# A change to a kernel

A Trainium2 kernel in Tile. Each change is traced through the code before it is run; then its result is given, and at the end why.

## The inputs

From the reference program:

~~~python
D_MODEL = 1024
BATCH = 1
SEQ = 256
DEPTH = 2
D_MIX = D_MODEL
D_RG = D_MIX // 2
RG_BLOCKS = 8
RG_BLOCK_W = D_RG // RG_BLOCKS
CONV_W = 4
RG_C = 8.0
GLA_HEADS = 4
GLA_VD = D_MIX - D_RG
GLA_KD = GLA_VD // 2
GLA_DK = GLA_KD // GLA_HEADS
GLA_DV = GLA_VD // GLA_HEADS
GLA_RANK = 16
GLA_TAU = 16.0
GLA_CHUNK = 64
D_IN = 2 * D_RG + 2 * GLA_KD + 2 * GLA_VD + GLA_RANK
D_FF = 2816
N_EXPERTS = 8
TOP_K = 2
N_DENSE = (DEPTH + 1) // 2
N_MOE = DEPTH // 2
EPS = 1e-6
CHUNK = 64
Q_BLOCK = 128
MLA_HEADS = 8
Q_LORA = 384
KV_LORA = 256
QK_NOPE = 64
QK_ROPE = 32
V_HEAD = 64
ROPE_THETA = 10000.0
MLSTM_HEADS = 8
MLSTM_HEAD_DIM = 64
MLSTM_W = MLSTM_HEADS * MLSTM_HEAD_DIM
MLSTM_CONV = 4
FFN_CONV = 3
MLA_W = MLA_HEADS * V_HEAD
IN_SIZES = (Q_LORA, KV_LORA, QK_ROPE,
            MLSTM_W, MLSTM_W, MLSTM_W, MLSTM_W,
            MLSTM_HEADS, MLSTM_HEADS,
            D_MODEL, D_MODEL)
IN_COLS = sum(IN_SIZES)
_drawn_inputs = setup_inputs
def setup_inputs(seed=0):
    out = dict(first_inputs(seed))
    for name, value in second_inputs(seed + 1).items():
        if name != "x":
            out[name + "_2"] = value
    return out
def setup_inputs(seed=0):
    import zlib
    import numpy as np
    out = dict(_drawn_inputs(seed))
    spreads = {}
    factors = {'rg_conv_b': 4.186,
     'rg_ba': 8.0,
     'rg_bx': 8.0,
     'gla_bg': 3.702,
     'gla_norm_g': 3.716,
     'norm_mix_w_2': 8.0,
     'q_norm_w_2': 8.0,
     'kv_norm_w_2': 8.0,
     'mlstm_conv_b_2': 64.0,
     'mlstm_head_norm_w_2': 8.0,
     'norm_ffn_w_2': 5.994,
     'ffn_conv_b_2': 6.382,
     'final_norm_w_2': 8.128}
    for name, (base, spread) in spreads.items():
        noise = np.random.default_rng([zlib.crc32(name.encode()), seed]).standard_normal(out[name].shape)
        drawn = base * np.exp(spread * noise) if base else spread * noise
        out[name] = __import__('jax').numpy.asarray(drawn.astype(out[name].dtype))
    for name, factor in factors.items():
        out[name] = (out[name] * factor).astype(out[name].dtype)
    return out
~~~

## The kernel

This version passes the check below. Parts that the changes do not touch are left out, as marked.

~~~python
from contextlib import ExitStack
import numpy as np
import concourse.bass as bass
from concourse import mybir
F32 = mybir.dt.float32
F32R = mybir.dt.float32r
I32 = mybir.dt.int32
U32 = mybir.dt.uint32
AF = mybir.ActivationFunctionType
ALU = mybir.AluOpType
AX = mybir.AxisListType
PSUM = bass.MemoryType.PSUM
P = 128
D = 1024
S = 256
KC = 8
EPS = 1e-6
DFF = 2816
NEXP = 8
# ... lines 20 to 25 left out
def constants():
    blocks, off = [], 0
    def put(name, a):
        nonlocal off
        full = np.zeros((P, a.shape[1]), np.float32)
        full[: a.shape[0]] = a
        CONST_COLS[name] = (off, a.shape[1])
        off += a.shape[1]
        blocks.append(full)
    i = np.arange(P)
    put("ident", np.eye(P))
    put("ones", np.ones((P, P)))
    put("lower", (i[:, None] < i[None, :]).astype(np.float32))
    same = (i[:, None] // 64) == (i[None, :] // 64)
# ... lines 40 to 46 stand in the diff
    g1 = np.zeros((32, P))
    g2 = np.zeros((32, P))
    for r in range(32):
        g1[r, 64 + r] = 1.0
        g1[r, 96 + swap[r]] = 1.0
        g2[r, 64 + swap[r]] = 1.0
        g2[r, 96 + r] = 1.0
    put("perm1", g1)
    put("perm2", g2)
    inv = (np.float32(10000.0) ** (-np.arange(16, dtype=np.float32) / np.float32(16)))[i % 16]
    put("inv", inv[:, None])
    first = (i % 32) < 16
    put("sgn_q", np.where(first, 1.0, -1.0)[:, None])
    put("sgn_k", np.where((i < 96) == first, -1.0, 1.0)[:, None])
    return np.concatenate(blocks, 1).astype(np.float32)
constants()
NCONST = sum(n for _, n in CONST_COLS.values())
class Kern:
    KP = 2
    def __init__(self, tc, A, out, ctx, dbg=None):
        self.tc, self.nc, self.A, self.out, self.ctx = tc, tc.nc, A, out, ctx
        self.dbg = dbg or {}
        pool = lambda name, **kw: ctx.enter_context(tc.tile_pool(name=name, **kw))
        self.cp = pool("const", bufs=1)
        self.wp = pool("wts", bufs=6)
        self.xp = pool("acts", bufs=1)
        self.ps = pool("psum", bufs=4, space=PSUM)
        self.uid = 0
        self.extra, self.turn = None, 0
    def nm(self, s):
        self.uid += 1
        return f"{s}_{self.uid}"
    def t(self, pool, shape, tag, dt=F32, bufs=None):
        kw = {} if bufs is None else {"bufs": bufs}
        return pool.tile(list(shape), dt, tag=tag, name=self.nm(tag), **kw)
    def bank(self, tag="mm", shape=(P, 512)):
        return self.ps.tile(list(shape), F32, tag=tag, name=self.nm(tag))
# ... lines 84 to 92 left out
    def stage(self, shape):
        if self.extra:
# ... lines 95 to 97 left out
            if self.turn < NEXTRA + NNRM:
                return self.scr(shape)
        return self.t(self.wp, shape, "ws", bufs=5)
    def wload(self, src, kc, n):
# ... lines 102 to 105 left out
        self.nc.sync.dma_start(out=f, in_=src.rearrange("(k p) n -> p k n", p=P))
        self.nc.scalar.copy(h, f)
        self.nc.vector.tensor_tensor(l, f, h, ALU.subtract)
        return h, l
    def pieces(self, src, nk, c0, n):
        k = 0
        while k < nk:
            kc = min(self.KP * 512 // n, nk - k)
            h, l = self.wload(src[k * P:(k + kc) * P, c0:c0 + n], kc, n)
# ... lines 115 to 117 left out
    def mm3(self, out, a, b, start, stop):
        mm = self.nc.tensor.matmul
        mm(out, lhsT=a[0], rhs=b[0], start=start, stop=False)
        mm(out, lhsT=a[0], rhs=b[1], start=False, stop=False)
        mm(out, lhsT=a[1], rhs=b[0], start=False, stop=stop)
    def wstat(self, src, c0, n, hT, nk=KC, tag="mm"):
        nt = n // P
        banks = [self.bank(tag, (P, 2, S)) for _ in range((nt + 1) // 2)]
        for k, wh, wl in self.pieces(src, nk, c0, n):
            for c in range(nt):
                cs = slice(c * P, (c + 1) * P)
                last = k == nk - 1 and (c % 2 == 1 or c == nt - 1)
                self.mm3(banks[c // 2][:, c % 2], (wh[:, cs], wl[:, cs]),
                         (hT[0][:, k, :], hT[1][:, k, :]), k == 0 and c % 2 == 0, last)
        return banks
    def xstat(self, src, c0, n, hT, nk=KC, tag="mm"):
        banks = [self.bank(tag) for _ in range(2)]
        for k, wh, wl in self.pieces(src, nk, c0, n):
            for t in range(2):
                ts = slice(t * P, (t + 1) * P)
                self.mm3(banks[t][:, :n], (hT[0][:, k, ts], hT[1][:, k, ts]), (wh, wl), k == 0, k == nk - 1)
        return banks
    def split(self, h, l, src):
        self.nc.scalar.copy(h, src)
        self.nc.vector.tensor_tensor(l, src, h, ALU.subtract)
    def split_scaled(self, h, l, src, w):
        self.nc.scalar.activation(h, src, AF.Copy, scale=w)
        self.nc.vector.scalar_tensor_tensor(l, src, w, h, op0=ALU.mult, op1=ALU.subtract)
    def transpose(self, out, in_):
        n = in_.shape[0]
        self.nc.tensor.transpose(out, in_, self.ident[:n, :n])
    def setup(self):
# ... lines 150 to 153 left out
        self.ones = self.c["ones"]
        self.nhalf = self.t(self.cp, (P, 8), "nhalf")
# ... lines 156 to 163 left out
        def columns(specs, tag, eng, pre=None):
# ... lines 165 to 181 left out
        v2 = lambda ap: ap.rearrange("t (r p) -> (t r) p", p=P)
# ... lines 183 to 187 left out
        self.XT = self.t(self.xp, (P, KC, S), "XT")
        def load_x():
# ... lines 190 to 197 left out
            for b in range(4):
# ... lines 199 to 203 left out
                nc.scalar.copy(self.XT[:, 2 * b:2 * b + 2], ps)
        self.load_x = load_x
        def soon():
            specs = []
            for i in range(2):
# ... lines 209 to 211 left out
                specs.append((("rg_conv_w", i), v2(A["rg_conv_w"][i]), 16))
# ... lines 213 to 218 left out
        self.rw = self.t(self.cp, (P, KC, NEXP), "rw")
        def later():
            nc.gpsimd.dma_start(out=self.rw, in_=A["router_w"][0].rearrange("(k p) e -> p k e", p=P))
            specs = []
            for i in range(2):
# ... lines 224 to 226 left out
                specs.append((("mlstm_conv_w_2", i), v2(A["mlstm_conv_w_2"][i]), 32))
# ... lines 228 to 236 left out
    def scr(self, shape, dt=F32):
        return self.t(self.xp, shape, "nrm", dt, 6)
    def softplus8(self, pool, lam):
# ... lines 240 to 242 left out
        z, w, w2, acc, m, r = tmp
        nc.scalar.activation(z, lam, AF.Abs)
        nc.scalar.activation(z, z, AF.Exp, scale=-1.0)
# ... lines 246 to 248 left out
        nc.vector.tensor_tensor(w2, w, w, ALU.mult)
        nc.vector.memset(acc, 1.0 / 17)
        for d in (15, 13, 11, 9, 7, 5, 3, 1):
            nc.vector.tensor_tensor(acc, acc, w2, ALU.mult)
# ... lines 253 to 255 left out
        nc.vector.tensor_scalar(acc, acc, 2.0, None, op0=ALU.mult)
        nc.vector.tensor_tensor(acc, acc, m, ALU.add)
        res = self.t(self.cp, (P, n), self.nm("sp8"))
        nc.vector.tensor_scalar(res, acc, 8.0, None, op0=ALU.mult)
        return res
    def ada_unit(self, i, grp):
# ... lines 262 to 264 left out
        acc = self.t(self.xp, (P, D), "ada", bufs=2)
        for k in range(KC):
            f = self.t(self.wp, (P, D), "ws", bufs=5)
            nc.sync.dma_start(out=f, in_=w[k * P:(k + 1) * P, grp * D:(grp + 1) * D])
# ... lines 269 to 277 left out
    def ada_finish(self):
        if self.ada_open is None:
            return
        nc = self.nc
        i, grp, acc = self.ada_open
        self.ada_open = None
        li = i % 2
        ps = self.bank("mm")
# ... lines 286 to 288 left out
        m = self.modcol(i, grp)
# ... lines 290 to 299 left out
        self.ada_finish()
    def modcol(self, i, grp):
        return self.mod[i][:, grp * 8:grp * 8 + 8]
    def need(self, i, *grps):
        while not {(i, g) for g in grps} <= self.ada_done:
            next(self.ada_it, None)
        if self.ada_open is not None and self.ada_open[:2] in {(i, g) for g in grps}:
            self.ada_finish()
    def rstd(self, ss, n, count, tag="rstd"):
        nc = self.nc
        v = self.t(self.xp, (P, n), tag + "v", bufs=4)
        nc.vector.tensor_scalar(v, ss, 1.0 / count, EPS, op0=ALU.mult, op1=ALU.add)
# ... lines 312 to 328 stand in the diff
    def bcast_rstd(self, ss, count):
        return self.bcast(self.rstd(ss, 2, count, tag="rstd2"))
    def bcast(self, r):
        nc = self.nc
        ps = self.bank("mm")
        for t in range(2):
            nc.tensor.matmul(ps[:, t * P:(t + 1) * P], lhsT=r[:, t:t + 1].to_broadcast([P, P]), rhs=self.ident,
                             start=(t == 0), stop=(t == 1))
        return ps[:, :S]
    def double_norm(self, g, gsc):
        nc = self.nc
        w = self.t(self.cp, (P, KC, 2), "onesg")
        nc.vector.memset(w[:, :, 0], 1.0)
        nc.vector.tensor_tensor(w[:, :, 1], g, g, ALU.mult)
        gg = self.t(self.cp, (P, KC), "gscg")
        nc.vector.tensor_tensor(gg, g, gsc, ALU.mult)
        ps = self.bank("mm", (P, 2, 2))
        for k in range(KC):
            sq = self.t(self.xp, (P, S), "sq", bufs=3)
            nc.scalar.activation(sq, self.XT[:, k], AF.Square)
# ... lines 349 to 360 stand in the diff
                nc.vector.scalar_tensor_tensor(self.XT[:, k], self.XT[:, k], g[:, k:k + 1], rb1, op0=ALU.mult, op1=ALU.mult)
        return gg, rb2, apply
    def norm_mod(self, sh, gsc, only_f=False, rb=None):
        nc = self.nc
        rb = self.token_rstd() if rb is None else rb
        if not only_f:
            h = self.t(self.xp, (P, KC, S), "hTh", F32R)
            l = self.t(self.xp, (P, KC, S), "hTl", F32R)
        fs = []
        for q in range(2):
            f = self.scr((P, 4, S))
            for j in range(4):
                k = q * 4 + j
                nc.vector.scalar_tensor_tensor(f[:, j], self.XT[:, k], gsc[:, k:k + 1], rb, op0=ALU.mult, op1=ALU.mult)
                if only_f:
                    nc.scalar.activation(f[:, j], f[:, j], AF.Identity, bias=sh[:, k:k + 1])
                else:
                    nc.scalar.activation(h[:, k], f[:, j], AF.Identity, bias=sh[:, k:k + 1])
                    nc.vector.scalar_tensor_tensor(l[:, k], f[:, j], sh[:, k:k + 1], h[:, k], op0=ALU.add, op1=ALU.subtract)
            fs.append(f)
        return fs if only_f else (h, l)
    def residual(self, acc, gate):
        for k in range(KC):
            self.nc.vector.scalar_tensor_tensor(self.XT[:, k], acc[k // 2][:, k % 2], gate[:, k:k + 1], self.XT[:, k],
                                                op0=ALU.mult, op1=ALU.add)
    def final_norm(self, g, dst=None):
        nc = self.nc
        rb = self.token_rstd()
        for k in range(KC):
            nc.vector.scalar_tensor_tensor(self.XT[:, k], self.XT[:, k], g[:, k:k + 1], rb, op0=ALU.mult, op1=ALU.mult)
        if dst is not None:
            self.emit(dst)
    def emit(self, dst):
        nc = self.nc
        for t in range(2):
            o = self.scr((P, D))
            for q in range(2):
                ps = self.bank("mm", (P, 4, P))
                for j in range(4):
                    self.transpose(ps[:, j], self.XT[:, q * 4 + j, t * P:(t + 1) * P])
                (nc.scalar.copy if q else nc.vector.tensor_copy)(o[:, q * 512:(q + 1) * 512], ps.rearrange("p a b -> p (a b)"))
                nc.sync.dma_start(out=dst[t * P:(t + 1) * P, q * 512:(q + 1) * 512], in_=o[:, q * 512:(q + 1) * 512])
    def acc_banks(self):
        return [self.bank("acc", (P, 2, S)) for _ in range(4)]
    def down(self, acc, src, r0, nk, aT, first, last):
        for k in range(0, nk, self.KP):
            kc = min(self.KP, nk - k)
            for n in range(2):
                wh, wl = self.wload(src[r0 + k * P:r0 + (k + kc) * P, n * 512:(n + 1) * 512], kc, 512)
                for c in range(4):
                    cs = slice(c * P, (c + 1) * P)
                    for j in range(kc):
                        kk = k + j
                        self.mm3(acc[n * 2 + c // 2][:, c % 2], (wh[:, j, cs], wl[:, j, cs]), (aT[0][:, kk], aT[1][:, kk]),
                                 first and kk == 0 and c % 2 == 0, last and kk == nk - 1 and c % 2 == 1)
    def hybrid(self, i, hT, mp):
        nc, A, col = self.nc, self.A, self.col
        w_in = A["w_in"][i]
        T = lambda shape, tag, dt=F32, bufs=None: self.t(mp, shape, tag, dt, bufs)
        mixH = T((P, KC, S), "mixH", F32R)
        mixL = T((P, KC, S), "mixL", F32R)
        fw = T((P, KC, 16), "fw")
        nc.gpsimd.dma_start(out=fw, in_=w_in[:, 2560:2576].rearrange("(k p) n -> p k n", p=P))
        fh, fl = T((P, KC, 16), "fwh", F32R), T((P, KC, 16), "fwl", F32R)
        self.split(fh, fl, fw)
# ... lines 426 to 428 left out
        for nme in ("rg_wa", "rg_wx"):
# ... lines 430 to 434 left out
            bd.append(b)
        qk = self.wstat(w_in, 1024, 512, hT)
        ps = self.bank("acc")
# ... lines 438 to 441 left out
        ps = self.bank("acc", (P, 2, S))
# ... lines 443 to 446 left out
        for hp in range(2):
            nc.vector.tensor_scalar(mn[:, hp * S:(hp + 1) * S], ps[:, hp], bg[:, hp:hp + 1], 0.0, op0=ALU.add, op1=ALU.min)
            nc.scalar.activation(ax[:, hp * S:(hp + 1) * S], ps[:, hp], AF.Abs, bias=bg[:, hp:hp + 1])
        nc.scalar.activation(ax, ax, AF.Exp, scale=-1.0)
        nc.scalar.activation(ax, ax, AF.Ln, bias=self.one_col)
        nc.vector.tensor_tensor(mn, mn, ax, ALU.subtract)
# ... lines 453 to 457 left out
        nc.vector.tensor_tensor(ch(d1), ch(B), ch(B)[:, :, 31:32].to_broadcast([P, 8, 64]), ALU.subtract)
        nc.vector.tensor_tensor(ch(d2), ch(B)[:, :, 63:64].to_broadcast([P, 8, 64]), ch(B), ALU.subtract)
        nc.scalar.activation(e1, d1, AF.Exp, scale=1.0 / 16)
        nc.scalar.activation(e2, d1, AF.Exp, scale=-1.0 / 16)
        nc.scalar.activation(e3, B, AF.Exp, scale=1.0 / 16)
        nc.scalar.activation(d2, d2, AF.Exp, scale=1.0 / 16)
        dec = T((P, 8), "dec")
        nc.scalar.activation(dec, ch(B)[:, :, 63], AF.Exp, scale=1.0 / 16)
# ... lines 466 to 489 left out
        ps = self.bank("acc", (P, 4, P))
# ... lines 491 to 496 left out
        for n in range(3):
# ... lines 498 to 504 left out
            for q in range(2):
                rr, cc = slice(q * 64, q * 64 + 64), slice(q * P, (q + 1) * P)
# ... lines 507 to 516 left out
        for c in range(4):
            x = px[c // 2][:, c % 2]
            nc.scalar.activation(u[:, c], x, AF.Identity, bias=cb[:, c:c + 1], scale=cw[:, 12 + c:13 + c])
# ... lines 520 to 525 left out
        for t in range(2):
            g = T((P, 4, P), f"G{t}")
            nc.scalar.activation(g, pg[t].rearrange("p (a b) -> p a b", a=4), AF.Silu)
            G.append(g)
        for t in range(2):
# ... lines 531 to 542 left out
            nc.vector.tensor_reduce(ss, sq, AX.X, ALU.add)
            r = self.rstd(ss, 4, P, tag="rstd4")
            og = self.scr((P, 4, P))
# ... lines 546 to 550 left out
            self.split_scaled(mixH[:, 4:8, t * P:(t + 1) * P], mixL[:, 4:8, t * P:(t + 1) * P], ps, col["gla_norm_g", i])
        r_, i_ = self.scr((P, 4, S)), self.scr((P, 4, S))
        ba, bx, rc = col["rg_ba", i], col["rg_bx", i], col["rg_c", i]
        for c in range(4):
# ... lines 555 to 557 left out
            nc.scalar.activation(r_[:, c], ps[:, 0], AF.Sigmoid, bias=ba[:, c:c + 1])
            nc.scalar.activation(i_[:, c], ps[:, 1], AF.Sigmoid, bias=bx[:, c:c + 1])
            nc.vector.tensor_scalar(r_[:, c], r_[:, c], rc[:, c:c + 1], None, op0=ALU.mult)
        s_, d_ = self.scr((P, 4, S)), self.scr((P, 4, S))
        nc.scalar.activation(s_, r_, AF.Tanh)
        a_ = r_
        nc.scalar.activation(a_, r_, AF.Exp, scale=-1.0)
# ... lines 565 to 575 left out
        for b in range(2):
            nc.scalar.activation(gg[:, 2 * b:2 * b + 2], pgt[b], AF.Gelu_apprx_tanh)
            nc.vector.tensor_tensor(gg[:, 2 * b:2 * b + 2], gg[:, 2 * b:2 * b + 2], d_[:, 2 * b:2 * b + 2], ALU.mult)
            self.split(mixH[:, 2 * b:2 * b + 2], mixL[:, 2 * b:2 * b + 2], gg[:, 2 * b:2 * b + 2])
        acc = self.acc_banks()
# ... lines 581 to 584 left out
    def swiglu(self, hT, fp):
        nc, A = self.nc, self.A
        w1, w3, w2 = A["ffn_w1"][0], A["ffn_w3"][0], A["ffn_w2"][0]
        groups = [(g * 512, min(512, DFF - g * 512)) for g in range((DFF + 511) // 512)]
        acc = None
        pend = None
        for c0, n in groups + [(None, 0)]:
            cur = None
            if c0 is not None:
                h1 = self.wstat(w1, c0, n, hT)
                s = []
                for b in h1:
                    x = self.t(fp, (P, 2, S), "silu", bufs=4)
                    nc.scalar.activation(x, b, AF.Silu)
                    s.append(x)
                h3 = self.wstat(w3, c0, n, hT)
                aH = self.t(fp, (P, n // P, S), "aH", F32R, bufs=2)
                aL = self.t(fp, (P, n // P, S), "aL", F32R, bufs=2)
                for b, x in enumerate(s):
                    nc.vector.tensor_tensor(x, h3[b], x, ALU.mult)
                    self.split(aH[:, 2 * b:2 * b + 2], aL[:, 2 * b:2 * b + 2], x)
                cur = (c0, n, aH, aL)
            if acc is None:
                acc = self.acc_banks()
            if pend is not None:
                p0, pn, pH, pL = pend
                self.down(acc, w2, p0, pn // P, (pH, pL), p0 == 0, p0 + pn == DFF)
            pend = cur
        return acc
# ... lines 614 to 696 stand in the diff
                for q in range(2):
                    ps = self.bank("mm", (P, 4, P))
                    for j in range(4):
                        cs = slice((q * 4 + j) * P, (q * 4 + j + 1) * P)
                        for t in range(2):
                            for z, part in enumerate((htH, htL)):
# ... lines 703 to 709 stand in the diff
                        cs = slice((b % 2 * 2 + j) * P, (b % 2 * 2 + j + 1) * P)
# ... lines 711 to 721 stand in the diff
                cur, pend = {}, None
# ... lines 723 to 729 stand in the diff
                    out = []
                    for w in (w1, w3):
                        ps = self.bank("mm")
                        for k, wh, wl in self.pieces(w[e], KC, c0, n):
                            self.mm3(ps[:, :n], (xH[:, k], xL[:, k]), (wh, wl), k == 0, k == KC - 1)
                        if not out:
                            s = self.t(ep, (P, 512), "esilu")
                            nc.scalar.activation(s[:, :n], ps[:, :n], AF.Silu)
                        out.append(ps)
                    nc.vector.tensor_tensor(s[:, :n], out[1][:, :n], s[:, :n], ALU.mult)
                    return s
                def second_products(e, c0, n, s):
                    ps = self.bank("mm", (P, 4, P))
                    nk = n // P
                    for j in range(nk):
                        self.transpose(ps[:, j], s[:, j * P:(j + 1) * P])
                    aH, aL = self.t(ep, (P, 4, P), "eaH", F32R), self.t(ep, (P, 4, P), "eaL", F32R)
                    self.split(aH[:, :nk], aL[:, :nk], ps[:, :nk])
                    if c0 == 0:
                        cur[e]["acc"] = [self.bank("acc") for _ in range(2)]
                    acc = cur[e]["acc"]
                    for k in range(0, nk, self.KP):
                        for h in range(2):
                            wh, wl = self.wload(w2[e][c0 + k * P:c0 + (k + self.KP) * P, h * 512:(h + 1) * 512], self.KP, 512)
                            for j in range(self.KP):
                                self.mm3(acc[h], (aH[:, k + j], aL[:, k + j]), (wh[:, j], wl[:, j]),
                                         c0 == 0 and k + j == 0, c0 + n == DFF and k + j == nk - 1)
                    if c0 + n == DFF:
# ... lines 758 to 768 stand in the diff
                            collect(e + 1)
                        if pend is not None:
                            second_products(*pend)
# ... lines 772 to 821 stand in the diff
        self.rot = {n: self.t(self.cp, (P, S), "rot_" + n) for n in ("q", "c", "s")}
        pi_ = self.scr((P, S), I32)
        b1, b2 = self.scr((P, 3, S)), self.scr((P, 3, S))
        pf, ang = b1[:, 0], b1[:, 1]
        nc.gpsimd.dma_start(out=pi_, in_=self.A["positions_2"].to_broadcast([P, S]))
        nc.vector.tensor_copy(pf, pi_)
        nc.vector.tensor_scalar(ang, pf, C["inv"], None, op0=ALU.mult)
        magic = 12582912.0
        res = []
        for phase in (0.0, 0.25):
            n, r = (b1[:, 2], b2[:, 0]) if phase else (b2[:, 1], b2[:, 2])
            nc.vector.tensor_scalar(n, ang, 1.0 / TWO_PI, phase, op0=ALU.mult, op1=ALU.add)
            nc.vector.tensor_scalar(n, n, magic, None, op0=ALU.add)
            nc.vector.tensor_scalar(n, n, -magic, None, op0=ALU.add)
            c1 = 6.28125
            c2 = float(np.float32(np.round((TWO_PI - c1) * 2 ** 21) / 2 ** 21))
            c3 = float(np.float32(TWO_PI - c1 - c2))
# ... lines 839 to 841 left out
            if phase:
                nc.vector.tensor_scalar(r, r, float(np.float32(np.pi / 2)), None, op0=ALU.add)
# ... lines 844 to 846 left out
            res.append(r)
        sn, cs = res
        nc.vector.tensor_copy(self.rot["c"], cs)
        nc.vector.tensor_scalar(self.rot["s"], sn, C["sgn_k"], None, op0=ALU.mult)
        nc.vector.tensor_copy(self.rot["q"][64:96], cs[64:96])
        nc.vector.tensor_scalar(self.rot["q"][96:128], sn[96:128], C["sgn_q"][96:128], None, op0=ALU.mult)
    def chan_norm(self, F, n, count, w, H, L):
        nc = self.nc
        sq = self.scr((P, n, S))
        nc.scalar.activation(sq, F, AF.Square)
        ps = self.bank("acc")
# ... lines 858 to 861 left out
        v = self.bcast_rstd(ps[:, 0:2], count)
        for k in range(n):
            nc.vector.scalar_tensor_tensor(F[:, k], F[:, k], w[:, k:k + 1], v, op0=ALU.mult, op1=ALU.mult)
        self.split(H, L, F)
    def mixer2(self, i, hT, mp):
        nc, A, col = self.nc, self.A, self.col
        w_in = A["w_in_2"][i]
        T = lambda shape, tag, dt=F32, bufs=None: self.t(mp, shape, tag, dt, bufs)
        E8 = lambda dt=F32: T((P, 8, S), "e8", dt, 4)
        E4 = lambda shape, dt=F32: self.t(self.xp, shape, "nrm", dt, 6)
# ... lines 872 to 879 left out
        self.split(gh, gl, gw)
# ... lines 881 to 885 left out
        (qH, qL), (vH, vL) = [[T((P, n, S), "y4", F32R, 4) for _ in range(2)] for n in (3, 2)]
        nc.scalar.copy(Fq[:, 0:2], b1[0])
# ... lines 888 to 891 left out
        nc.scalar.copy(Fk[:, 1], b2[0][:, 0])
# ... lines 893 to 898 left out
        def conv(g):
            bs = self.wstat(w_in, 672 + g * 512, 512, hT)
            for b in range(2):
                for j in range(2):
                    c = g * 4 + b * 2 + j
                    x, u = bs[b][:, j], mqk[:, c]
                    nc.scalar.activation(u, x, AF.Identity, bias=cb[:, c:c + 1], scale=cw[:, 24 + c:25 + c])
# ... lines 906 to 909 left out
            nc.scalar.activation(mqk[:, g * 4:g * 4 + 4], mqk[:, g * 4:g * 4 + 4], AF.Silu)
# ... lines 911 to 915 left out
        nc.scalar.activation(ig, pgate[:8, :S], AF.Identity, bias=gb[:8])
        nc.scalar.activation(tmp, pgate[32:40, :S], AF.Abs, bias=gb[32:40])
        nc.vector.tensor_scalar(mn, pgate[32:40, :S], gb[32:40], 0.0, op0=ALU.add, op1=ALU.min)
        nc.scalar.activation(tmp, tmp, AF.Exp, scale=-1.0)
        nc.scalar.activation(tmp, tmp, AF.Ln, bias=self.one_col[:8])
        nc.vector.tensor_tensor(lf, mn, tmp, ALU.subtract)
        nc.vector.tensor_tensor_scan(Bc, self.c["seg"][:8, :S], lf, 0.0, op0=ALU.mult, op1=ALU.add)
        a = ig
        nc.vector.tensor_tensor(a, ig, Bc, ALU.subtract)
        m = T((8, 5), "mst")
        nc.vector.memset(m[:, 0:1], 0.0)
        seg1 = self.ones[:8, :64]
        for n in range(4):
            cs = slice(n * 64, (n + 1) * 64)
# ... lines 930 to 932 left out
        wi, fl, ws, nM = R[:, 0], R[:, 1], R[:, 2], R[:, 3]
# ... lines 934 to 939 left out
        ps = self.bank("acc", (P, 2, 4, 8))
# ... lines 941 to 946 left out
        ps = self.bank("acc", (P, 4, 4))
# ... lines 948 to 974 left out
        for g in range(2):
            wh, wl = self.wload(A["w_ukv_2"][i][:, g * 512:(g + 1) * 512], 2, 512)
            for b in range(2):
                ps = self.bank("acc", (P, 2, S))
                for hh in range(2):
                    cs = slice((b * 2 + hh) * P, (b * 2 + hh + 1) * P)
# ... lines 981 to 993 left out
        ps = self.bank("acc", (P, 2, S))
# ... lines 995 to 1166 left out
        acc = self.acc_banks()
        self.down(acc, A["w_out_2"][i], 0, 8, (mH, mL), True, True)
        return acc
    def conv_ffn(self, i, hT, fp):
        nc, A, col = self.nc, self.A, self.col
        wu, wd = A["ffn_w_up_2"][i], A["ffn_w_down_2"][i]
        groups = [(g * 512, min(512, DFF - g * 512)) for g in range((DFF + 511) // 512)]
        taps = [col["ffn_conv_w_2", i, j] for j in range(3)]
        cb = col["ffn_conv_b_2", i]
        acc, pend = None, None
# ... lines 1177 to 1186 left out
        for c0, n in groups + [(None, 0)]:
            cur = None
            if c0 is not None:
# ... lines 1190 to 1198 left out
                cur = (c0, n, aH, aL)
# ... lines 1200 to 1206 left out
    def run(self, stop=None, block2_only=False):
        A = self.A
# ... lines 1209 to 1214 left out
        rb = self.token_rstd()
# ... lines 1216 to 1218 left out
        for i in range(0 if not block2_only else 2, 2):
# ... lines 1220 to 1224 left out
            with self.tc.tile_pool(name=f"mix{i}", bufs=1) as mp:
# ... lines 1226 to 1233 left out
            if i == 0:
                self.rate = RATES[1]
                hT = self.norm_mod(self.modcol(i, 3), self.modcol(i, 4))
                with self.tc.tile_pool(name=f"ffn{i}", bufs=1) as fp:
# ... lines 1238 to 1250 left out
        for i in range(2, 4):
            self.need(i, 0, 1)
            if i == 2 and not block2_only:
                gg, rb, apply = self.double_norm(self.col["final_g"], self.modcol(i, 1))
# ... lines 1255 to 1261 left out
            with self.tc.tile_pool(name=f"mix{i}", bufs=1) as mp:
# ... lines 1263 to 1270 left out
            with self.tc.tile_pool(name=f"ffn{i}", bufs=1) as fp:
# ... lines 1272 to 1297 left out
~~~

## The check

Each version is built for the chip and then run in the instruction-level simulator with its race detector on. The run must end, and the outputs must be finite and agree with the reference within bounds. A version can fail by a data race, a semaphore race, a deadlock, NaN or inf, wrong values, a read of memory that it has not written, or a refusal by the build. The simulator fills memory that was never written with NaN and refuses most reads of bytes that still belong to an earlier tile. Tile gives a tile its slot at its first write; tiles of one tag take their slots in the order in which the code first writes them, while other ready work may be reordered; a deadlock over slots is found when the kernel is built.

## Change 1, to the kernel above

~~~diff
--- before.py
+++ after.py
@@ -40,7 +40,7 @@
     allowed = same & (i[:, None] <= i[None, :])
     put("causal", allowed.astype(np.float32))
     put("cap", np.where(allowed, 0.0, -1e30))
-    put("slots", np.tile(i[None, :], (P, 1)))
+    put("slots", np.tile(i[None, :] + 1, (P, 1)))
     put("experts", np.tile(np.arange(8)[None, :], (P, 1)))
     put("seg", np.tile((np.arange(512) % 64 != 0).astype(np.float32)[None, :], (P, 1)))
     swap = (i + 16) % 32
@@ -312,17 +312,15 @@
         r = self.t(self.xp, (P, n), tag, bufs=4)
         nc.gpsimd.tensor_tensor(r, v, self.nhalf[:, :n], ALU.pow)
         return r
-    def token_rms(self, also=None):
+    def token_rms(self, tag="mm"):
         nc = self.nc
-        ps = self.bank("mm")
+        ps = self.bank(tag)
         for k in range(KC):
             sq = self.t(self.xp, (P, S), "sq", bufs=3)
             nc.scalar.activation(sq, self.XT[:, k], AF.Square)
             for t in range(2):
                 nc.tensor.matmul(ps[:, t:t + 1], lhsT=sq[:, t * P:(t + 1) * P], rhs=self.one_col,
                                  start=(k == 0 and t == 0), stop=(k == KC - 1 and t == 1))
-            if also is not None:
-                also(k)
         return self.rstd(ps[:, 0:2], 2, D, tag="rstd2")
     def token_rstd(self):
         return self.bcast(self.token_rms())
@@ -349,12 +347,13 @@
             for t in range(2):
                 nc.tensor.matmul(ps[:, :, t], lhsT=sq[:, t * P:(t + 1) * P], rhs=w[:, k],
                                  start=(k == 0 and t == 0), stop=(k == KC - 1 and t == 1))
-        r1 = self.rstd(ps[:, 0], 2, D, tag="rstd2")
-        q = self.t(self.xp, (P, 2), "ss2", bufs=1)
-        nc.vector.tensor_tensor(q, r1, r1, ALU.mult)
-        nc.vector.tensor_tensor(q, q, ps[:, 1], ALU.mult)
-        r2 = self.rstd(q, 2, D, tag="rstd2")
-        nc.vector.tensor_tensor(r2, r1, r2, ALU.mult)
+        v1, v2 = self.t(self.xp, (P, 2), "ss1", bufs=1), self.t(self.xp, (P, 2), "ss2", bufs=1)
+        nc.vector.tensor_scalar(v1, ps[:, 0], 1.0 / D, EPS, op0=ALU.mult, op1=ALU.add)
+        nc.vector.scalar_tensor_tensor(v2, v1, EPS * D, ps[:, 1], op0=ALU.mult, op1=ALU.add)
+        r1, r2 = [self.t(self.xp, (P, 2), "rstd2", bufs=4) for _ in range(2)]
+        nc.vector.tensor_scalar(v2, v2, 1.0 / D, None, op0=ALU.mult)
+        for r, v in ((r2, v2), (r1, v1)):
+            nc.gpsimd.tensor_tensor(r, v, self.nhalf[:, :2], ALU.pow)
         rb2, rb1 = self.bcast(r2), self.bcast(r1)
         def apply():
             for k in range(KC):
@@ -614,83 +613,86 @@
     def moe(self, sh, gsc, mid):
         nc, A = self.nc, self.A
         w1, w3, w2 = A["moe_w1"][0], A["moe_w3"][0], A["moe_w2"][0]
+        gate = self.modcol(1, 5)
         with ExitStack() as ctx:
             mo = ctx.enter_context(self.tc.tile_pool(name="moe", bufs=1))
             T = lambda shape, tag, dt=F32, bufs=None: self.t(mo, shape, tag, dt, bufs)
             rw, rwg, rc = self.rw, T((P, KC, NEXP), "rwg"), T((P, NEXP), "rc")
             nc.vector.tensor_tensor(rwg, rw, gsc[:, :, None].to_broadcast([P, KC, NEXP]), ALU.mult)
-            ps = self.bank("mm")
+            ps = self.bank("acc")
             for k in range(KC):
                 nc.tensor.matmul(ps[:, :NEXP], lhsT=sh[:, k:k + 1].to_broadcast([P, P]), rhs=rw[:, k],
                                  start=(k == 0), stop=(k == KC - 1))
             nc.vector.tensor_copy(rc, ps[:, :NEXP])
-            ps = self.bank("mm", (P, 2, NEXP))
-            def route(k):
+            r = self.token_rms("acc")
+            ps = self.bank("acc", (P, 2, NEXP))
+            for k in range(KC):
                 for t in range(2):
                     nc.tensor.matmul(ps[:, t], lhsT=self.XT[:, k, t * P:(t + 1) * P], rhs=rwg[:, k],
                                      start=(t == 0 and k == 0), stop=(t == 1 and k == KC - 1))
-            r = self.token_rms(route)
             lg = T((P, 2, NEXP), "lg")
             for t in range(2):
                 nc.vector.scalar_tensor_tensor(lg[:, t], ps[:, t], r[:, t:t + 1], rc, op0=ALU.mult, op1=ALU.add)
-            rb = self.bcast(r)
             mx, mi = T((P, 2, 8), "mx"), T((P, 2, 8), "mi", U32)
             for t in range(2):
                 nc.vector.max(mx[:, t], lg[:, t])
                 nc.vector.max_index(mi[:, t], mx[:, t], lg[:, t])
             mf = T((P, 2, 2), "mf")
             nc.vector.tensor_copy(mf, mi[:, :, 0:2])
+            sel, gates, oh = T((P, 2, NEXP), "sel"), T((P, 2, NEXP), "gates"), T((P, 2, NEXP), "oh")
+            for t in range(2):
+                nc.vector.tensor_scalar(sel[:, t], self.c["experts"], mf[:, t, 0:1], None, op0=ALU.is_equal)
+                nc.vector.tensor_scalar(oh[:, t], self.c["experts"], mf[:, t, 1:2], None, op0=ALU.is_equal)
+            both = T((P, 2, NEXP), "both")
+            nc.vector.tensor_tensor(both, sel, oh, ALU.add)
+            ps = self.bank("acc", (P, 3, NEXP))
+            nc.tensor.matmul(ps[:, 0], lhsT=self.c["lower"], rhs=both[:, 0], start=True, stop=False)
+            nc.tensor.matmul(ps[:, 1], lhsT=self.ones, rhs=both[:, 0], start=False, stop=False)
+            nc.tensor.matmul(ps[:, 1], lhsT=self.c["lower"], rhs=both[:, 1], start=False, stop=False)
+            nc.tensor.matmul(ps[:, 2], lhsT=self.ones, rhs=both[:, 0], start=False, stop=False)
+            nc.tensor.matmul(ps[:, 2], lhsT=self.ones, rhs=both[:, 1], start=False, stop=True)
+            pos = T((P, 2, NEXP), "pos")
+            nc.vector.scalar_tensor_tensor(pos, ps[:, 0:2], 1.0, both, op0=ALU.add, op1=ALU.mult)
+            cnt, cnti = T((P, 1), "cnt"), T((P, 1), "cnti", I32)
+            nc.vector.tensor_reduce(cnt, ps[:, 2], AX.X, ALU.max)
+            nc.vector.tensor_copy(cnti, cnt)
+            htH, htL = (self.t(self.xp, (P, 2, D), n, F32R) for n in ("hTh", "hTl"))
+            for q in range(2):
+                f = self.scr((P, 4, S))
+                for j in range(4):
+                    k = q * 4 + j
+                    nc.vector.tensor_scalar(f[:, j], self.XT[:, k], gsc[:, k:k + 1], None, op0=ALU.mult)
+                for t in range(2):
+                    ps = self.bank("mm", (P, 4, P))
+                    for j in range(4):
+                        self.transpose(ps[:, j], f[:, j, t * P:(t + 1) * P])
+                    cs = slice(q * 512, (q + 1) * 512)
+                    self.split_scaled(htH[:, t, cs], htL[:, t, cs], ps.rearrange("p a b -> p (a b)"), r[:, t:t + 1])
             ex, rs = T((P, 2), "ex"), T((P, 2), "rs")
             nc.vector.tensor_tensor(ex, mx[:, :, 1], mx[:, :, 0], ALU.subtract)
             nc.scalar.activation(ex, ex, AF.Exp)
             nc.vector.tensor_scalar(rs, ex, 1.0, None, op0=ALU.add)
             nc.vector.reciprocal(rs, rs)
             nc.vector.tensor_tensor(ex, ex, rs, ALU.mult)
-            sel, gates, oh = T((P, 2, NEXP), "sel"), T((P, 2, NEXP), "gates"), T((P, 2, NEXP), "oh")
             for t in range(2):
-                nc.vector.tensor_scalar(sel[:, t], self.c["experts"], mf[:, t, 0:1], None, op0=ALU.is_equal)
-                nc.vector.tensor_scalar(oh[:, t], self.c["experts"], mf[:, t, 1:2], None, op0=ALU.is_equal)
                 nc.vector.tensor_scalar(gates[:, t], sel[:, t], rs[:, t:t + 1], None, op0=ALU.mult)
                 nc.vector.scalar_tensor_tensor(gates[:, t], oh[:, t], ex[:, t:t + 1], gates[:, t], op0=ALU.mult, op1=ALU.add)
-            nc.vector.tensor_tensor(sel, sel, oh, ALU.add)
-            ps = self.bank("acc", (P, 3, NEXP))
-            nc.tensor.matmul(ps[:, 0], lhsT=self.c["lower"], rhs=sel[:, 0], start=True, stop=False)
-            nc.tensor.matmul(ps[:, 1], lhsT=self.ones, rhs=sel[:, 0], start=False, stop=False)
-            nc.tensor.matmul(ps[:, 1], lhsT=self.c["lower"], rhs=sel[:, 1], start=False, stop=False)
-            nc.tensor.matmul(ps[:, 2], lhsT=self.ones, rhs=sel[:, 0], start=False, stop=False)
-            nc.tensor.matmul(ps[:, 2], lhsT=self.ones, rhs=sel[:, 1], start=False, stop=True)
-            pos = T((P, 2, NEXP), "pos")
-            nc.vector.scalar_tensor_tensor(pos, ps[:, 0:2], 1.0, sel, op0=ALU.add, op1=ALU.mult)
-            nc.vector.tensor_scalar(pos, pos, -1.0, None, op0=ALU.add)
-            cnt, cnti = T((P, 1), "cnt"), T((P, 1), "cnti", I32)
-            nc.vector.tensor_reduce(cnt, ps[:, 2], AX.X, ALU.max)
-            nc.vector.tensor_copy(cnti, cnt)
-            hf = self.norm_mod(sh, gsc, only_f=True, rb=rb)
-            htH, htL = (self.t(self.xp, (P, 2, D), n, F32R) for n in ("hTh", "hTl"))
-            for t in range(2):
-                for q in range(2):
-                    ps = self.bank("mm", (P, 4, P))
-                    for j in range(4):
-                        self.transpose(ps[:, j], hf[q][:, j, t * P:(t + 1) * P])
-                    cs = slice(q * 512, (q + 1) * 512)
-                    self.split(htH[:, t, cs], htL[:, t, cs], ps.rearrange("p a b -> p (a b)"))
-            YT = T((P, KC, S), "YT")
-            def dispatch(pool, e, base, dt):
-                m = self.t(pool, (P, 2, P), "pm", bufs=2)
+            def dispatch(pool, e, base, dt, pre="", bufs=2):
+                mr = self.t(pool, (P, 2, P), pre + "pmr", F32R, bufs=bufs)
                 for t in range(2):
-                    nc.vector.tensor_scalar(m[:, t], self.c["slots"], float(base), pos[:, t, e:e + 1],
+                    nc.vector.tensor_scalar(mr[:, t], self.c["slots"], float(base), pos[:, t, e:e + 1],
                                             op0=ALU.add, op1=ALU.is_equal)
-                mr = self.t(pool, (P, 2, P), "pmr", F32R, bufs=2)
-                nc.vector.tensor_copy(mr, m)
+                m = self.t(pool, (P, 2, P), pre + "pm", bufs=bufs)
+                nc.vector.tensor_copy(m, mr)
                 ps = self.bank("mm", (P, 2, P))
                 for t in range(2):
                     self.transpose(ps[:, t], m[:, t])
-                mT = self.t(pool, (P, 2, P), "pmT", dt, bufs=2)
+                mT = self.t(pool, (P, 2, P), pre + "pmT", dt, bufs=bufs)
                 nc.vector.tensor_copy(mT, ps)
                 ps = self.bank("mm")
                 for t in range(2):
                     nc.tensor.matmul(ps[:, 0:1], lhsT=m[:, t], rhs=gates[:, t, e:e + 1], start=(t == 0), stop=(t == 1))
-                sg = self.t(pool, (P, 1), "sgate", bufs=2)
+                sg = self.t(pool, (P, 1), pre + "sgate", bufs=bufs)
                 nc.vector.tensor_copy(sg, ps[:, 0:1])
                 return mr, mT.rearrange("p a b -> p (a b)"), sg
             def gather(mr, sink):
@@ -703,7 +705,7 @@
                                 nc.tensor.matmul(ps[:, j], lhsT=part[:, t, cs], rhs=mr[:, t],
                                                  start=(j == 0 and t == 0 and z == 0), stop=(j == 3 and t == 1 and z == 1))
                     sink(q, ps)
-            def combine(mT, parts, h, first):
+            def combine(mT, parts, h):
                 for b in (2 * h, 2 * h + 1):
                     ps = self.bank("mm", (P, 2, S))
                     for j in range(2):
@@ -711,11 +713,10 @@
                         for z, part in enumerate(parts):
                             nc.tensor.matmul(ps[:, j], lhsT=part[:, cs], rhs=mT, start=(j == 0 and z == 0),
                                              stop=(j == 1 and z == len(parts) - 1))
-                    y = YT[:, b * 2:b * 2 + 2]
-                    if first:
-                        nc.vector.tensor_copy(y, ps)
-                    else:
-                        nc.vector.tensor_tensor(y, y, ps, ALU.add)
+                    for j in range(2):
+                        k = b * 2 + j
+                        nc.vector.scalar_tensor_tensor(self.XT[:, k], ps[:, j], gate[:, k:k + 1], self.XT[:, k],
+                                                       op0=ALU.mult, op1=ALU.add)
             groups = [(g * 512, min(512, DFF - g * 512)) for g in range((DFF + 511) // 512)]
             with self.tc.tile_pool(name="experts", bufs=2) as ep:
                 self.extra = ep
@@ -723,7 +724,13 @@
                 def collect(e):
                     mr, mT, sg = dispatch(ep, e, 0, F32R)
                     xH, xL = self.t(ep, (P, KC, P), "xgH", F32R, XGB), self.t(ep, (P, KC, P), "xgL", F32R, XGB)
-                    gather(mr, lambda q, ps: self.split(xH[:, q * 4:q * 4 + 4], xL[:, q * 4:q * 4 + 4], ps))
+                    def sink(q, ps):
+                        for j in range(4):
+                            k = q * 4 + j
+                            nc.scalar.activation(xH[:, k], ps[:, j], AF.Identity, bias=sh[:, k:k + 1])
+                            nc.vector.scalar_tensor_tensor(xL[:, k], ps[:, j], sh[:, k:k + 1], xH[:, k],
+                                                           op0=ALU.add, op1=ALU.subtract)
+                    gather(mr, sink)
                     cur[e] = dict(x=(xH, xL), mT=mT, sg=sg)
                 def first_products(e, c0, n):
                     xH, xL = cur[e]["x"]
@@ -758,11 +765,57 @@
                         for h in range(2):
                             oH, oL = self.t(ep, (P, 512), "oeH", F32R, 1), self.t(ep, (P, 512), "oeL", F32R, 1)
                             self.split_scaled(oH, oL, acc[h], cur[e]["sg"])
-                            combine(cur[e]["mT"], (oH, oL), h, e == 0)
+                            combine(cur[e]["mT"], (oH, oL), h)
+                def spill():
+                    count = nc.values_load(cnti[0:1, 0:1], min_val=0, max_val=S)
+                    with self.tc.If(count > P):
+                        for e in range(NEXP):
+                            mr, mT, sg = dispatch(ep, e, P, F32, "s", 1)
+                            x = self.scr((P, KC, P))
+                            def sink(q, ps):
+                                for j in range(4):
+                                    k = q * 4 + j
+                                    nc.scalar.activation(x[:, k], ps[:, j], AF.Identity, bias=sh[:, k:k + 1])
+                            gather(mr, sink)
+                            acc = [self.bank("acc") for _ in range(2)]
+                            def load(src, n):
+                                w = self.scr((P, 2, 512))
+                                nc.sync.dma_start(out=w[:, :, :n], in_=src.rearrange("(k p) n -> p k n", p=P))
+                                return w
+                            for c0, n in groups:
+                                out = []
+                                for w in (w1, w3):
+                                    ps = self.bank("mm")
+                                    for k in range(0, KC, 2):
+                                        wt = load(w[e][k * P:(k + 2) * P, c0:c0 + n], n)
+                                        for j in range(2):
+                                            nc.tensor.matmul(ps[:, :n], lhsT=x[:, k + j], rhs=wt[:, j, :n],
+                                                             start=(k + j == 0), stop=(k + j == KC - 1))
+                                    out.append(ps)
+                                s = self.t(ep, (P, 512), "ssilu", bufs=2)
+                                nc.scalar.activation(s[:, :n], out[0][:, :n], AF.Silu)
+                                nc.vector.tensor_tensor(s[:, :n], out[1][:, :n], s[:, :n], ALU.mult)
+                                ps = self.bank("mm", (P, 4, P))
+                                nk = n // P
+                                for j in range(nk):
+                                    self.transpose(ps[:, j], s[:, j * P:(j + 1) * P])
+                                a = self.t(ep, (P, 4, P), "ssilu", bufs=2)
+                                nc.vector.tensor_copy(a[:, :nk], ps[:, :nk])
+                                for k in range(0, nk, 2):
+                                    for h in range(2):
+                                        wt = load(w2[e][c0 + k * P:c0 + (k + 2) * P, h * 512:(h + 1) * 512], 512)
+                                        for j in range(2):
+                                            nc.tensor.matmul(acc[h], lhsT=a[:, k + j], rhs=wt[:, j], start=(c0 == 0 and k + j == 0),
+                                                             stop=(c0 + n == DFF and k + j == nk - 1))
+                            for h in range(2):
+                                o = self.t(ep, (P, 512), "ssilu", bufs=2)
+                                nc.scalar.activation(o, acc[h], AF.Copy, scale=sg)
+                                combine(mT, (o,), h)
                 collect(0)
                 for e in range(NEXP):
                     if e == 4:
                         mid()
+                        spill()
                     for c0, n in groups:
                         s = first_products(e, c0, n)
                         if c0 + n == DFF and e + 1 < NEXP:
@@ -772,50 +825,6 @@
                         pend = (e, c0, n, s)
                 second_products(*pend)
                 self.extra = None
-            count = nc.values_load(cnti[0:1, 0:1], min_val=0, max_val=S)
-            with self.tc.tile_pool(name="spill", bufs=2) as fp, self.tc.If(count > P):
-                for e in range(NEXP):
-                    mr, mT, sg = dispatch(fp, e, P, F32)
-                    x = self.t(fp, (P, KC, P), "fx")
-                    gather(mr, lambda q, ps: nc.scalar.copy(x[:, q * 4:q * 4 + 4], ps))
-                    acc = [self.bank("acc") for _ in range(2)]
-                    def load(src, n):
-                        w = self.t(fp, (P, 2, 512), "fw")
-                        nc.sync.dma_start(out=w[:, :, :n], in_=src.rearrange("(k p) n -> p k n", p=P))
-                        return w
-                    for c0, n in groups:
-                        out = []
-                        for w in (w1, w3):
-                            ps = self.bank("mm")
-                            for k in range(0, KC, 2):
-                                wt = load(w[e][k * P:(k + 2) * P, c0:c0 + n], n)
-                                for j in range(2):
-                                    nc.tensor.matmul(ps[:, :n], lhsT=x[:, k + j], rhs=wt[:, j, :n],
-                                                     start=(k + j == 0), stop=(k + j == KC - 1))
-                            out.append(ps)
-                        s = self.t(fp, (P, 512), "fs")
-                        nc.scalar.activation(s[:, :n], out[0][:, :n], AF.Silu)
-                        nc.vector.tensor_tensor(s[:, :n], out[1][:, :n], s[:, :n], ALU.mult)
-                        ps = self.bank("mm", (P, 4, P))
-                        nk = n // P
-                        for j in range(nk):
-                            self.transpose(ps[:, j], s[:, j * P:(j + 1) * P])
-                        a = self.t(fp, (P, 4, P), "fa")
-                        nc.vector.tensor_copy(a[:, :nk], ps[:, :nk])
-                        for k in range(0, nk, 2):
-                            for h in range(2):
-                                wt = load(w2[e][c0 + k * P:c0 + (k + 2) * P, h * 512:(h + 1) * 512], 512)
-                                for j in range(2):
-                                    nc.tensor.matmul(acc[h], lhsT=a[:, k + j], rhs=wt[:, j], start=(c0 == 0 and k + j == 0),
-                                                     stop=(c0 + n == DFF and k + j == nk - 1))
-                    for h in range(2):
-                        o = self.t(fp, (P, 512), "fo")
-                        nc.scalar.activation(o, acc[h], AF.Copy, scale=sg)
-                        combine(mT, (o,), h, False)
-            gate = self.modcol(1, 5)
-            for k in range(KC):
-                nc.vector.scalar_tensor_tensor(self.XT[:, k], YT[:, k], gate[:, k:k + 1], self.XT[:, k],
-                                               op0=ALU.mult, op1=ALU.add)
     def rotary(self):
         nc = self.nc
         C = self.c
~~~

### Trace

1. The diff, hunk by hunk.
 - "slots": `i[None, :]` becomes `i[None, :] + 1`, so columns run 1..128. The width is unchanged.
 - `token_rms(tag)`: the bank tag is selectable and the `also` callback is removed.
 - placeholder
 - `moe` front: routing banks move to tag "acc", `both` replaces the in-place sum, the -1 on `pos` goes, and `norm_mod(only_f=True)` is replaced by scaled transposes.
 - `dispatch`: `mr` is written first, then `m`; a tag prefix and a bufs argument are added.
 - `combine`: YT goes, and XT is updated directly with `gate`.
 - `collect`: the gather sink adds the `sh` bias.
 - `spill()`: the overflow branch moves inside the experts pool, after `mid()` at e == 4, and uses "nrm", "ssilu", "spm*" and "acc".
 - The final YT/gate loop is removed.

2. Slot numbers. For the token of rank 0, `pos` = (0+1)*1 = 1, and column 0 holds 0+1 = 1, a match at base 0. Rank 127 gives 128, matched by column 127. Rank 128 gives 129, matched in the spill by column 0, since 1+128 = 129. An unselected token has pos 0, while slots+base is at least 1. Could an unselected token match? No: the smallest left side is 1.

3. `double_norm` algebra. Before: r1 = v1^-½ and r2 = r1·(r1²·g/D + eps)^-½, which equals (g/D + eps·v1)^-½. After: v2 = (v1·EPS·D + g)/D = eps·v1 + g/D, raised to -½. The two are identical. `ps[:, 1]` is the only PSUM tensor input of the `scalar_tensor_tensor`, and `v1` is SBUF. The gpsimd pow reads only SBUF `v` and `nhalf`. "rstd2" has four slots; r2 is written before r1, and two live tiles fit in either order.

4. Routing banks. "acc" has four banks. The sequence is rc, rms, route, counts; each is read by VectorE and then dead. Route: start is true only at t=0,k=0. At t=1,k=0 its columns 8..15 have clear bits from that start and are overwritten, then added to, as the Trainium skill's PSUM page states. Counts: one start on `ps[:, 0]`, then `ps[:, 1]` and `ps[:, 2]` overwrite once and add once. The values are right.

5. `both` against `sel`. Gates are now computed after the counts. Does `sel` still hold only the top-1 mask? `nc.vector.tensor_tensor(both, sel, oh, ALU.add)` leaves it intact, so gates = sel·rs + oh·ex, with `rs` and `ex` written above them. All of it precedes `collect(0)`.

6. Normalised rows. Before: the transpose of XT·gsc·rb + sh. Now f = XT·gsc, transposed to tokens × channels, and `split_scaled(..., r[:, t:t + 1])` multiplies each token partition by its own rstd. The shift is per channel, and after the gather channels are again partitions, so `bias=sh[:, k:k + 1]` fits. `xL` = (ps + sh) - xH is the matching residue. htH and htL cover t=0..1 and q=0..1, columns 0..511 and 512..1023, so all 2048 elements are written. VectorE gets one PSUM input, `ps`, and `xH` is SBUF.
 Empty slots now hold `sh`, not 0. Do they leak? Their `mT` row is zero and `sg` = 0, and the expert output is finite, so their contribution is 0.

7. `dispatch`. is_equal gives 0.0 or 1.0, exact in F32R. `m` is an F32 copy, used for the transpose and for the gate matmul against F32 gates. The gather pairs F32R `mr` with F32R parts. The spill's combine pairs F32 `o` with F32 `mT`, and the main one pairs F32R with F32R. No mixed pair arises.

8. XT updated during the loop. The first combine comes in `second_products` for expert 0's last group, issued while e = 1. Earlier readers of XT are token_rms, route and the two `f` builds, all before `collect(0)`. Later gathers read htH and htL, never XT. A write after those reads is ordered by Tile's access tracking. Sum of gate·y_e over experts equals gate·sum. Each k in 0..7 is hit once per expert: h=0 gives b 0,1 (k 0..3), h=1 gives k 4..7. `mid`'s body is passed in from left-out lines; whether it reads XT is not printed.

9. Where is `gate` written? `modcol(1, 5)` is only a slice of `self.mod[1]`. Its first read moves from after all experts to expert 0's combine. The writer is the adaptive unit (1,5), finished by `ada_finish` through `need` or the background iterator. The `need` calls before moe fall in left-out lines. Many loads come before that read: at n=512 each group makes 8 first-product loads (2 weights × 4 pieces) plus 4 down loads (k = 0,2 times h = 0,1). No printed line shows (1,5) unwritten at that point. The question stays open as a residual risk.

10. Spill slots. At e == 4, live tiles are cur[3]'s two "acc" banks (group 5 of expert 3 is pending), its "esilu" tile, cur[3]'s and cur[4]'s "pmT" and "sgate" tiles, and cur[4]'s xg tiles.
 - "acc": 2 held + 2 spill = 4 banks. The next spill expert reuses its own two after `combine`, so the held pair is not needed back.
 - "mm": `out` holds two, then `ps` for transposes; each is consumed before the next trip. Four suffice.
 - "nrm": `x` holds one of 6 for the whole expert, and loads rotate through the other five. Earlier stage tiles have all their readers before the branch. (P,8,128) and (P,2,512) are both 4096 bytes, equal to (P,4,S).
 - "ssilu": s, then a, then the next s. With 2 slots, the second s replaces the first, whose last reader is the transpose before `a`. o for h=0 and h=1 follow the same rule.
 - "spmr", "spm", "spmT", "ssgate" have one slot each. Expert e+1 writes them after expert e's last `combine`. The prefix keeps them apart from cur[4]'s live "pmT" and "sgate".
 No cycle closes.

11. Held PSUM group. Does the spill's `start` clear expert 3's partial sums? The flag clears only its own 2 KiB bank, and expert 3's tiles keep other banks because their last accesses come after the branch. The pending sums survive.

12. `count` comes from `cnti`, written before any expert, with the same bounds as before. If the branch is skipped, XT is simply not incremented; if taken, 8 read-modify-writes per k are added. Either path leaves XT complete.

13. Space. Added in the experts pool: 3 × 1024 + 32 + 2 × 2048 = 7200 bytes. The moe pool loses YT, 8192, and gains `both`, 64. The net is 928 bytes less. "ss1" adds a padded 32 bytes to the acts pool; the total elsewhere cannot be formed from printed lines.

14. Weighing. Arithmetic, slot offsets, dtypes, bank counts and tag rotations all close. The riskiest new access is the early read of `gate[:, k:k + 1]`, whose writer is ordered by left-out lines; an unwritten column there would be met first. The riskiest printed access is the early XT write, closed by gathers reading only htH and htL. The forecast is that the version passes.

Verdict before the run: it passes the check (chance of passing: 77 in 100).

### Result

The version deadlocked.

~~~text
DeadlockException: Deadlock detected!
Tile pmr_3536_15684 (needed by I-15685, InstTensorScalarPtr from kernel.py::683) is waiting for a slot of tag 'pmr' of pool 'experts' (bufs=2); all of that tag's slots are held by pmr_3028_13678, pmr_3282_14681.
Tile acc_1872_9385 (needed by I-9326, BassTileConditionalBlock from kernel.py::771) is waiting for a slot of tag 'acc' of pool 'psum' (bufs=4); only 2 of that tag's slots are held (by acc_1677_8557, acc_1678_8558), but this control-flow block can't start until as many are free as its body uses.
Tile wh_2821_12876 (needed by I-12879, InstTensorCopy from kernel.py::107) is waiting for a slot of tag 'wh' of pool 'wts' (bufs=6); all of that tag's slots are held by wh_2801_12801, wh_2804_12813, wh_2807_12825, wh_2810_12837, wh_2815_12852, wh_2818_12864.
Tile ws_2861_13031 (needed by I-13034, InstDMACopy from kernel.py::106) is waiting for a slot of tag 'ws' of pool 'wts' (bufs=5); all of that tag's slots are held by ws_2820_12875, ws_2847_12980, ws_2850_12992, ws_2853_13004, ws_2858_13019.
Tile wx_2864_13043 (needed by I-13046, InstDMACopy from kernel.py::106) is waiting for a slot of tag 'wx' of pool 'experts' (bufs=4); all of that tag's slots are held by wx_2823_12887, wx_2829_12907, wx_2832_12919, wx_2844_12968.
If the tiles on a line above must be live at the same time, raise bufs= for their tag or give some of them another tag.
  line 1303, in kernel: with tile.TileContext(nc) as tc:
~~~

## Trying a fix

The second line is the root: the conditional block at I-9326 waits for tag 'acc'. Two of four slots are held by acc_1677_8557 and acc_1678_8558, and the block cannot start until as many are free as its body uses. The body opens two banks for each of 8 experts, so the two free slots do not satisfy it, whatever step 10 adds up. The held pair is expert 3's `cur[e]["acc"]`: its last group still sits in `pend` when `spill()` is traced, and the `second_products(*pend)` that ends those banks comes after the block. Each waits on the other; the 'pmr', 'wh', 'ws' and 'wx' lines are later work piled up behind. The added `spill()` call set it off. A repair that finishes the pending group before the call frees all four banks and keeps the early spill.

~~~diff
--- before.py
+++ after.py
@@ -816,4 +816,6 @@
                     if e == 4:
                         mid()
+                        second_products(*pend)
+                        pend = None
                         spill()
                     for c0, n in groups:
~~~

At e == 4, `pend` is expert 3's last group. Finishing it reads both of its banks, so no 'acc' tile lives across the branch. Setting `pend` to None keeps the group from being added twice, and `collect(4)` has already run. No tile or tag is added. The message names neither 'mm' nor 'nrm' as short for the block. What remains is a fault hidden so far, chiefly the early read of `gate`; passing is likelier. Chance of passing: 79 in 100.

The patched version passed the check.

The run confirms that finishing the pending group before `spill()` lets the build end and the check pass; it does not show how many 'acc' slots the body was counted for, and the patched version was not run on a chip. Two banks for each of 8 experts make 16 tiles, and the patched version builds with four slots, so the block does not need a slot for each of the 16 tiles; that two free slots fall short is what the message says, not what that product shows. The patch cures the fault and keeps the early spill. It gives up, at `e == 4` alone, the order that puts the next expert's first products ahead of the pending second products. That the held pair is expert 3's is read from the printed code; the message names no expert.

## Why change 1 failed

The rule is printed in the message: a control-flow block starts only when as many slots are free as its body uses. It cannot start on fewer free slots and wait for the rest tile by tile, as straight-line code can.

The held banks cannot come free first, because the pending group's `ps = self.bank("mm", (P, 4, P))` is written after the body's "mm" tiles of the same tag, and the last reads of both banks depend on it. Before the change the branch stood after the final `second_products(*pend)`, where no expert held an "acc" bank.

On a chip. The build stops while the instructions are being ordered, so no program exists and nothing reaches a chip.

The trace in hindsight. Step 10 went wrong: "2 held + 2 spill = 4 banks. The next spill expert reuses its own two after `combine`". It took two free slots to be enough for the branch, and closed with "No cycle closes" without asking when the block may start or which later-written instruction frees the held pair.

Step 11 stated the key fact, that the tiles' "last accesses come after the branch", but used it only for zero-region safety. Step 14 repeated the error when it said that "bank counts and tag rotations all close".

The sums in step 13, 7200 bytes added and a net 928 less, recount correctly. The `gate` risk left open in step 9 did not come true: the patched version keeps the early read and passes.

To carry over. For any conditional block, as when one moves into a software-pipelined loop, list the tiles of each shared tag that are still held by work written after it. Compare the remaining slots with the slots that the whole body uses, which are not always just those that one trip holds, and check whether the holders' release needs a tag or tensor that the body touches first.
